# A change to a kernel

A Trainium2 kernel in Tile. Each change is traced through the code before it is run; then its result is given, and at the end why.

## The inputs

From the reference program:

~~~python
D_MODEL = 1024
BATCH = 1
SEQ = 2048
DEPTH = 1
DEC_BATCH = 8
DEC_SEQ = 16
PAST_LEN = 1024
CHUNK = 64
D_CONV = D_MODEL // 2
D_ATTN = D_MODEL - D_CONV
N_HEADS = 8
HEAD_DIM = D_ATTN // N_HEADS
CONV_WIDTH = 31
D_FF = -(-8 * D_MODEL // (3 * 256)) * 256
IN_COLS = 2 * D_CONV + 3 * D_ATTN + N_HEADS
Q_BLOCK = 128
EPS = 1e-6
NEG_INF = -1e30
kernel_name = 'hybrid_conformer_conv_fox_adaln_step'
_drawn_inputs = setup_inputs
def setup_inputs(seed: int = 0) -> dict:
    key = jax.random.key(seed)
    ks = jax.random.split(key, 24)
    def nrm(k, shape, scale):
        return jax.random.normal(k, shape, jnp.float32) * scale
    L = DEPTH
    return {
        'x_prompt': nrm(ks[0], (BATCH, SEQ, D_MODEL), 1.0),
        'x_sample': nrm(ks[1], (DEC_BATCH, DEC_SEQ, D_MODEL), 1.0),
        'cache_k': nrm(ks[2], (L, DEC_BATCH, PAST_LEN, N_HEADS, HEAD_DIM), 1.0),
        'cache_v': nrm(ks[3], (L, DEC_BATCH, PAST_LEN, N_HEADS, HEAD_DIM), 1.0),
        'cache_logf': jax.nn.log_sigmoid(2.0 + nrm(ks[4], (L, DEC_BATCH, PAST_LEN, N_HEADS), 1.0)),
        'state_conv': nrm(ks[5], (L, DEC_BATCH, CONV_WIDTH - 1, D_CONV), 0.5),
        'c_prompt': nrm(ks[6], (BATCH, D_MODEL), 1.0),
        'c_sample': nrm(ks[7], (DEC_BATCH, D_MODEL), 1.0),
        'w_ada': nrm(ks[8], (L, D_MODEL, 6 * D_MODEL), D_MODEL ** -0.5),
        'b_ada': nrm(ks[9], (L, 6 * D_MODEL), 0.02),
        'norm1_g': 1.0 + nrm(ks[10], (L, D_MODEL), 0.02),
        'w_in': nrm(ks[11], (L, D_MODEL, IN_COLS), D_MODEL ** -0.5),
        'b_f': 2.0 + nrm(ks[12], (L, N_HEADS), 0.5),
        'q_norm_g': 1.0 + nrm(ks[13], (L, N_HEADS, HEAD_DIM), 0.02),
        'k_norm_g': 1.0 + nrm(ks[14], (L, N_HEADS, HEAD_DIM), 0.02),
        'conv_w': nrm(ks[15], (L, CONV_WIDTH, D_CONV), CONV_WIDTH ** -0.5),
        'conv_b': nrm(ks[16], (L, D_CONV), 0.02),
        'conv_ln_g': 1.0 + nrm(ks[17], (L, D_CONV), 0.02),
        'conv_ln_b': nrm(ks[18], (L, D_CONV), 0.02),
        'w_out': nrm(ks[19], (L, D_MODEL, D_MODEL), D_MODEL ** -0.5),
        'norm2_g': 1.0 + nrm(ks[20], (L, D_MODEL), 0.02),
        'w_gate': nrm(ks[21], (L, D_MODEL, D_FF), D_MODEL ** -0.5),
        'w_up': nrm(ks[22], (L, D_MODEL, D_FF), D_MODEL ** -0.5),
        'w_down': nrm(ks[23], (L, D_FF, D_MODEL), D_FF ** -0.5),
    }
def setup_inputs(seed=0):
    import zlib
    import numpy as np
    out = dict(_drawn_inputs(seed))
    spreads = {}
    factors = {'norm1_g': 2.95,
     'q_norm_g': 8.0,
     'k_norm_g': 3.02,
     'conv_b': 6.087,
     'conv_ln_g': 8.0,
     'conv_ln_b': 8.0,
     'norm2_g': 4.48,
     'cache_logf': 2.792}
    for name, (base, spread) in spreads.items():
        noise = np.random.default_rng([zlib.crc32(name.encode()), seed]).standard_normal(out[name].shape)
        drawn = base * np.exp(spread * noise) if base else spread * noise
        out[name] = __import__('jax').numpy.asarray(drawn.astype(out[name].dtype))
    for name, factor in factors.items():
        out[name] = (out[name] * factor).astype(out[name].dtype)
    return out
~~~

## The kernel

This version passes the check below. Parts that the changes do not touch are left out, as marked.

~~~python
from contextlib import ExitStack, contextmanager
import concourse.bass as bass
import concourse.tile as tile
from concourse import mybir
F32 = mybir.dt.float32
F32R = mybir.dt.float32r
BF16 = mybir.dt.bfloat16
I32 = mybir.dt.int32
AF = mybir.ActivationFunctionType
ALU = mybir.AluOpType
AX = mybir.AxisListType
PSUM = bass.MemoryType.PSUM
DRAM = bass.MemoryType.DRAM
P = 128
D = 1024
CB = D // P
T = 2048
NTP = T // P
NT = NTP + 1
TT = NT * P
NS = 8
QS = 16
H = 8
HD = 64
NP = H // 2
PAST = 1024
DC = 512
CW = 31
HIST = CW - 1
FF = 2816
NF = FF // P
EPS = 1e-6
NEG = -1e30
NB = 384
BLOCKS1 = [(b, min(b + NB, TT)) for b in range(0, TT, NB)]
CHUNKS = [(0, 384), (384, 768), (768, 1152), (1152, 1536), (1536, 1920), (1920, 2048), (2048, 2176)]
HALVES = [(0, 368), (368, 736), (736, 1096), (1096, 1456), (1456, 1816), (1816, 2176)]
NW = 368
PAIRS = [(HALVES[i][0], HALVES[i][1] - HALVES[i][0]) for i in (0, 2, 4)]
KC = [(0, 4), (4, 8), (8, 11)]
QK_TAPS = 7.5
BANKS = {"u": 3, "cv": 2, "tr": 2, "ss": 1}
STEPS = [(p, qb) for p in range(NP) for qb in range(4)]
AHEAD = 32
LEAD = 48
FIRST = 2
BACK = 1.0
MAXIMA_BY, BACK_BY = 30, 100
PLAIN = {0: 0, 1: 1, 6: 3}
SUMS = {3: 0, 2: 1, 4: 2, 5: 3}
BANK8 = ("u", "cv", "tr", "u", "ss", "u", "cv", "tr")
OUT_ORDER = (4, 5, 6, 7, 0, 1, 2, 3)
AUX = 96
def f32(ap):
    return ap.bitcast(F32)
@contextmanager
def later(tc, by):
    tc.cur_priority += by
    try:
        yield
    finally:
        tc.cur_priority -= by
def weave(*items):
    live = [[g, max(1, n), 0] for g, n in items]
    while live:
        it = min(live, key=lambda x: (x[2] + 0.5) / x[1])
        try:
            next(it[0])
            it[2] += 1
        except StopIteration:
            live.remove(it)
def together(*gens):
    live = list(gens)
    while live:
        live = [g for g in live if next(g, 1) is None]
        if live:
            yield
def drain(gen):
    for _ in gen:
        pass
def newton_rsqrt(nc, y, t, v, steps, pin=lambda ins: None):
    for _ in range(steps):
        pin(nc.vector.scalar_tensor_tensor(t, y, -0.5, y, ALU.mult, ALU.mult))
        pin(nc.vector.tensor_tensor(t, t, v, ALU.mult))
        pin(nc.vector.scalar_tensor_tensor(y, t, 1.5, y, ALU.add, ALU.mult))
def rsqrt(nc, pool, v, tag):
    shape = list(v.shape)
    y = pool.tile(shape, F32, tag=tag + "y", name=tag + "y")
    t = pool.tile(shape, F32, tag=tag + "t", name=tag + "t")
    nc.vector.tensor_scalar(y.bitcast(I32), v.bitcast(I32), 1, None, ALU.arith_shift_right)
    nc.vector.tensor_scalar(y.bitcast(I32), y.bitcast(I32), -1, 0x5F3759DF, ALU.mult, ALU.add)
    newton_rsqrt(nc, y, t, v, 3)
    return y
def sample_view(ap):
    return ap.rearrange("p (s q) -> p s q", s=NS)
def per_stream(ap):
    return ap.unsqueeze(2).broadcast_to([P, NS, QS])
class Layer:
    def __init__(self, tc, a):
        self.tc, self.nc, self.a = tc, tc.nc, a
    def pool(self, name, bufs, **kw):
        return self.tc.tile_pool(name=name, bufs=bufs, reuse_waits="tile", **kw)
    def bank(self, tag, name, shape=(P, 512)):
        return self.ps.tile(list(shape), F32, tag=tag, name=name, bufs=BANKS[tag])
    def wide(self, name, dt=F32R, shape=(P, D)):
        return self.big.tile(list(shape), dt, tag="W", name=name)
    def pin(self, ins):
        if self.pinned is not None:
            self.after(ins, self.pinned)
        self.pinned = ins
    def tables(self, name, last):
        self.after(self.nc.scalar.preload_act_table_set(name), last)
    def after(self, ins, last):
        self.tc.add_manual_dep(
            ins.ins, last.ins.name,
            mybir.DependencyInfo(mybir.DependencyClass.NoSync, mybir.DependencyReason.DATA), reason="order")
    def run(self, stop=99):
# ... lines 118 to 120 left out
        with ExitStack() as ctx:
            d = self.dram = ctx.enter_context(tc.tile_pool(name="dram", bufs=1, space=DRAM))
# ... lines 123 to 126 left out
            self.h_d = d.tile([P, CB, 2, TT], F32, name="h_d")
            self.u_d = d.tile([P, 4, HIST + T], F32, name="u_d")
            self.y_d = d.tile([P, 4, TT], F32, name="y_d")
            self.q_d = d.tile([H, P, T], F32, name="q_d")
            self.k_d = d.tile([H, P + 2, T], F32, name="k_d")
            self.cat_d = d.tile([P, CB, TT], F32, name="cat_d")
            self.x1_d = d.tile([P, CB, TT], F32, name="x1_d")
            self.ht_d = d.tile([P, 3, 7, 4, NW], F32, name="ht_d")
            self.r_d = d.tile([len(HALVES), P, NW], F32, name="r_d")
            self.gt_d = d.tile([P, 3, 7, NF // 2, NW], F32, name="gt_d")
            self.sup_d = d.tile([NF, 4, P, 512], F32, name="sup_d")
            self.sdn_d = d.tile([3, 4, 4, P, 512], F32, name="sdn_d")
            self.bias_d = d.tile([4, NS * H, PAST // 4], F32, name="bias_d")
            self.biasn_d = d.tile([NS * H, QS], F32, name="biasn_d")
            self.qs_d = d.tile([P, NP, P], F32, name="qs_d")
            self.sum_d = d.tile([NP, 4, 4, 512], F32, name="sum_d")
            self.inv_d = d.tile([NP, 4, 2, 512], F32, name="inv_d")
# ... lines 144 to 160 left out
    def load_constants(self, later=False):
        nc, c, a = self.nc, self.cst, self.a
        def load(name, shape, pool=c):
            t = pool.tile(shape, F32, name=name)
            (nc.sync if later else nc.gpsimd).dma_start(t, a[name])
            return t
# ... lines 167 to 179 left out
        self.mod = [self.keep.tile([P, CB, 9], F32, name=f"mod{i}") for i in range(6)]
        self.logf = c.tile([P, NT, H], F32, name="logf")
        self.off = c.tile([P, 5, H], F32, name="off")
        self.ones = c.tile([P, P], F32, name="ones")
        nc.vector.memset(self.ones, 1.0)
        self.mean = c.tile([P, P], F32, name="mean")
        nc.vector.memset(self.mean, 1.0 / (32 * DC))
    def silu_c(self, sp):
        nc = self.nc
        cT = sp.tile([P, CB, 9], F32, name="cT", bufs=1)
        nc.sync.dma_start(cT, self.a["cT"])
        self.sT = self.cst.tile([P, CB, 32], F32, name="sT")
        nc.vector.memset(self.sT, 0.0)
        sg = sp.tile([P, CB, 9], F32, name="sgc", bufs=1)
        nc.scalar.activation(sg, cT, AF.Sigmoid)
        nc.vector.tensor_tensor(self.sT[:, :, 0:9], cT, sg, ALU.mult)
    def ada_load(self, i, c, ws):
        for v, w in zip(i, ws):
            self.nc.sync.dma_start(w, self.a["w_ada"][v * CB + c].rearrange("p k m -> p (k m)"))
        return ws
    def ada(self, i, c, ws, sp, pm):
# ... lines 201 to 206 left out
        m = sp.tile([P, 2 * P], F32, tag="mada", name="mada", bufs=1)
# ... lines 208 to 217 left out
    def ada_rest(self, sp):
        nc, a = self.nc, self.a
        for c in range(CB):
            pm = None
            for h in range(2):
                w = sp.tile([P, 4, 512], F32, tag="wa4", name="wa4", bufs=1)
# ... lines 224 to 230 left out
            m = sp.tile([P, 512], F32, tag="ma4", name="ma4", bufs=1)
# ... lines 232 to 241 left out
    def open_input(self):
        self.L, self.R, self.LC, self.RS = (ExitStack() for _ in range(4))
        self.cst = self.L.enter_context(self.pool(name="cst", bufs=1))
        self.lp = self.L.enter_context(self.pool(name="lp", bufs=1))
        self.cv = self.LC.enter_context(self.pool(name="conv", bufs=1))
        self.hp = self.R.enter_context(self.pool(name="hp", bufs=16, side="right"))
        self.stage = self.RS.enter_context(self.pool(name="stage", bufs=3, side="right"))
        self.nconv, self.conv, self.conv_done, self.credit, self.todo = 0, None, 0, 0, []
        self.lf_bank = "tr"
        self.uS = self.cv.tile([P, 4, NS, HIST + QS], F32, name="uS")
    def split(self, wp, c0, w, c, nm, lo_engine):
        nc = self.nc
        raw = self.stage.tile([P, D], F32, tag="st", name="wraw")
        nc.sync.dma_start(raw[:, :w], self.a["w_in"][c * P:(c + 1) * P, c0:c0 + w])
        hi, lo = ((wp.tile([P, w], F32R, name=f"{nm}{k}{c}") if wp else self.wide(f"{nm}{k}{c}")) for k in "hl")
        nc.scalar.activation(hi, raw[:, :w], AF.Copy)
        lo_engine.tensor_tensor(lo, raw[:, :w], f32(hi), ALU.subtract)
        return hi, lo
    def project_u_v(self, ctx):
# ... lines 261 to 266 left out
        def mm_u(pz, j, c, h, n):
            hi, lo = Wu[c]
            m = slice(j * P, (j + 1) * P)
            for k, (w, x) in enumerate(((hi, h[0]), (lo, h[0]), (hi, h[1]))):
                nc.tensor.matmul(pz[:, :n], w[:, m], x[:, :n], start=(c == 0 and k == 0), stop=(c == CB - 1 and k == 2))
        def gate(pa, pg, j, b0, b1):
            n, npr = b1 - b0, min(b1, T) - b0
            sg = sp.tile([P, NB], F32, tag="sg", name="sg")
            self.gated = nc.scalar.activation(sg[:, :n], pg[:, :n], AF.Sigmoid)
            u = sp.tile([P, NB], F32, tag="u", name="u")
            self.pin(nc.vector.tensor_tensor(u[:, :npr], pa[:, :npr], sg[:, :npr], ALU.mult))
            nc.sync.dma_start(self.u_d[:, j, HIST + b0:HIST + b0 + npr], u[:, :npr])
            if npr < n:
                self.pin(nc.vector.tensor_tensor(self.uS[:, j, :, HIST:], sample_view(pa[:, npr:n]), sample_view(sg[:, npr:n]), ALU.mult))
        def project_v(b0, b1, hs, done):
            for i, t in enumerate(range(b0 // P, b1 // P)):
                m = slice(i * P, (i + 1) * P)
                for half, (c0, c1) in enumerate(((0, 260), (260, 520))):
# ... lines 285 to 291 left out
                    v = sp.tile([P, 260], F32, tag="v", name="v")
# ... lines 293 to 300 left out
        def load(c):
            i = (0, 1)
            return self.ada_load(i, c, [self.wide("wada", F32) if c < 3 else ep.tile([P, D], F32, tag="wa", name="wada") for _ in i])
# ... lines 304 to 321 left out
        zero = sp.tile([P, 4, HIST], F32, tag="u", name="zero")
        nc.vector.memset(zero, 0.0)
        nc.sync.dma_start(self.u_d[:, :, 0:HIST], zero)
        bf = sp.tile([P, H], F32, name="bf", bufs=1)
# ... lines 326 to 336 left out
        for bi, (b0, b1) in enumerate(BLOCKS1):
# ... lines 338 to 347 left out
            if b1 == TT:
                self.Wqk = []
                for j in range(CB):
                    raw = stage.tile([P, D], F32, tag="st", name="wqraw")
# ... lines 352 to 365 left out
    def conv_state(self, xp):
        nc, a = self.nc, self.a
        raw = xp.tile([P, 4 * NS * HIST], F32, tag="st", name="straw")
        nc.sync.dma_start(raw, a["stT"])
        nc.gpsimd.tensor_copy(self.uS[:, :, :, 0:HIST].rearrange("p j s k -> p (j s) k"),
                              raw.rearrange("p (j k) -> p j k", k=HIST))
        out = xp.tile([P, 4 * NS, HIST], F32, tag="st", name="uout")
        nc.gpsimd.tensor_copy(out, self.uS[:, :, :, QS:].rearrange("p j s k -> p (j s) k"))
        nc.sync.dma_start(a["o_conv_s"], out.rearrange("p j k -> p (j k)"))
        nc.sync.dma_start(a["o_conv_p"], self.u_d[:, :, T:])
    def h_block(self, b0, b1, xp, sp, hp, ep=None):
# ... lines 377 to 379 left out
        ss = sp.tile([P, 4], F32, tag="ss", name="ss")
        for i in range(m):
            x = xp.tile([P, D], F32, tag="st", name="x") if xp else self.wide("x", F32)
# ... lines 383 to 385 left out
        r, t = (sp.tile([P, 4], F32, tag="rs" + k, name="rs" + k)[:, :m] for k in "yt")
# ... lines 387 to 396 left out
        for i in range(m):
            dg = sp.tile([P, P], F32, tag="dg", name="dg")
            nc.gpsimd.tensor_scalar(dg, self.ident, r[:, i:i + 1], 0.0, ALU.mult, ALU.add)
            nc.tensor.matmul(pr[:, i * P:(i + 1) * P], self.ones, dg, start=True, stop=True)
        R = sp.tile([P, NB], F32, tag="R", name="R")
        nc.scalar.copy(R[:, :n], pr[:, :n])
        yield
        for c in range(CB):
            hx = hp.tile([P, 2, NB], F32R, tag="hx", name="hx")
            hh, hl = hx[:, 0], hx[:, 1]
            h = (ep or hp).tile([P, NB], F32, tag="h", name="h", bufs=4 if ep else 3)
# ... lines 408 to 419 left out
    def project_q_k(self):
        tc, nc, a = self.tc, self.nc, self.a
        hp = self.hp
        W = self.Wqk
        raw = self.stage.tile([P, 4, P], F32, tag="st", name="constraw")
# ... lines 425 to 427 left out
        self.hsel = self.lp.tile([P, 2, P], F32R, name="hsel")
        nc.scalar.copy(self.hsel, raw[:, 0:2])
        self.masks = self.cst.tile([P, 3, P], F32R, name="masks")
# ... lines 431 to 436 left out
        def load(b0, b1):
            n = b1 - b0
            hs = []
            for c in range(CB):
                hx = hp.tile([P, 2, NB], F32R, tag="hx", name="hqx")
                nc.sync.dma_start(f32(hx[:, :, :n]), self.h_d[:, c, :, b0:b1])
                hs.append((hx[:, 0], hx[:, 1]))
            return hs
        def product(j, hs, n):
# ... lines 446 to 452 left out
            zs = zp.tile([P, NB], F32, tag="z", name="zs", bufs=13)
            nc.scalar.copy(zs[:, :n], z[:, :n])
            sq = zp.tile([P, NB], F32, tag="sq", name="sq", bufs=5)
            nc.scalar.activation(sq[:, :n], z[:, :n], AF.Square)
            return zs, sq
        def sums(ss, w, sqs, n):
            for g in range(NP):
                nc.tensor.matmul(ss[32 * g:32 * g + 32, :n], self.hsum[:, w, :], sqs[g][:, :n], start=(w == 0), stop=(w == 1),
                                 tile_position=(0, 32 * g))
        def finish(b0, b1, zs, ss, sqs, tag):
            n = b1 - b0
            sums(ss, 1, sqs, n)
            v = zp.tile([P, NB], F32, tag="v", name="rv", bufs=1)[:, :n]
            self.pin(nc.vector.tensor_scalar(v, ss[:, :n], 1.0 / HD, EPS, ALU.mult, ALU.add))
            y = zp.tile([P, NB], F32, tag="y", name="ry", bufs=1)[:, :n]
# ... lines 468 to 470 left out
            newton_rsqrt(nc, y, zp.tile([P, NB], F32, tag="t", name="rt", bufs=1)[:, :n], v, 1, self.pin)
            rh = zp.tile([P, NB], F32R, tag="rh", name="rh", bufs=1)[:, :n]
            nc.scalar.activation(rh, y, AF.Copy)
            yield
            X = zp.tile([P, NB], F32R, tag="X", name="X")
            self.pin(nc.vector.scalar_tensor_tensor(X[:, :n], f32(rh), self.himask[:, 0:1], y, ALU.mult, ALU.subtract))
            yield
            for g in range(NP):
                for w in range(2):
                    if w == 0 or 2 * n > 512:
                        bank, at = self.bank(tag, "R"), 0
                    R = bank[:, at:at + n]
# ... lines 483 to 485 left out
                    y = zp.tile([P, NB], F32, tag="qn", name="qn")
                    nc.vector.scalar_tensor_tensor(y[:, :n], zs[w][g][:, :n], self.gain[:, w, g:g + 1], R, ALU.mult, ALU.mult)
                    parts = zp.tile([P, 2, NB], F32R, tag="qp", name="qp")
# ... lines 489 to 523 left out
    def log_forget(self, t0, t1, sp):
# ... lines 525 to 527 left out
        e, d, z, r = (sp.tile([P, 32], F32, tag="lf" + i, name="lf" + i, bufs=1)[:, :n] for i in "edzr")
# ... lines 529 to 553 left out
        sums = sp.tile([P, 2, 4, H], F32, tag="lfs", name="lfs", bufs=1)
# ... lines 555 to 565 left out
        hi = sp.tile([P, 4, H], F32R, tag="lfh", name="lfh", bufs=1)
        parts = sp.tile([P, 2, 4, H], F32, tag="lfp", name="lfp", bufs=1)
# ... lines 568 to 573 left out
        ct = sp.tile([64, P], F32, tag="lft", name="lft", bufs=1)
        nc.scalar.copy(ct, pt[:64, :])
        for w in range(2):
            for i in range(4):
                r0 = (w * 4 + i) * H
                nc.sync.dma_start(self.k_d[:, P + w, (t0 + i) * P:(t0 + i + 1) * P], ct[r0:r0 + H, :])
    def parts(self, taps, done):
        self.conv_part(taps, done)
        for g in self.todo[:]:
            if next(g, 1):
                self.todo.remove(g)
    def conv_part(self, taps, done):
        self.credit = min(self.credit, 1) + taps
        while self.credit > 0:
            if self.conv is None:
                if self.nconv == len(CHUNKS) or CHUNKS[self.nconv][1] > done:
                    return
                self.conv = self.conv_taps(self.nconv)
                self.nconv += 1
            c0, c1 = CHUNKS[self.nconv - 1]
            self.credit -= (c1 - c0 + P) / (NB + P)
            if next(self.conv, 1):
                self.conv = None
    def conv_taps(self, ch):
# ... lines 598 to 601 left out
        for jp in range(2):
            js = slice(2 * jp, 2 * jp + 2)
            cu = cv.tile([P, 2, HIST + NB], F32, tag="cu", name="cu", bufs=3)
# ... lines 605 to 607 left out
            def shaped(ap):
                return ap[:, :n] if prompt else sample_view(ap[:, :n])
            if c1 <= 1920:
                acc = [shaped(self.bank("cv", "cv")) for _ in range(2)]
            else:
                at = cv.tile([P, 2, NB], F32, tag="ca", name="ca")
# ... lines 614 to 627 left out
    def conv_norm(self, ch, sp, bank, lane):
# ... lines 629 to 631 left out
        def tile(name, shape=(P, 256), k=""):
            return sp.tile(list(shape), F32, tag=name + lane + k, name=name)
# ... lines 634 to 637 left out
        def channel_mean(src):
            for j in range(4):
                self.pe(bank[32 * j:32 * j + 32, :n], self.ones[:, 0:32], src[j], start=True, stop=True, tile_position=(0, 32 * j))
            yield
            m = tile("cm")
            self.copy(m[:, :n], bank[:, :n])
            yield
            self.pe(bank[:, :n], self.mean, m[:, :n], start=True, stop=True)
            yield
# ... lines 647 to 681 left out
    def operands(self):
        nc, a = self.nc, self.a
        self.Z = [self.cst.tile([P, P], F32, name=f"Z_{i}") for i in range(2)]
        aux = {}
        for k, r, v in (("v", slice(AUX, AUX + 1), -1.0), ("t", slice(HD, HD + 2), 1.0)):
            aux[k] = self.lp.tile([P, P], F32, name="aux" + k)
            nc.gpsimd.memset(aux[k], 0.0)
            nc.gpsimd.memset(aux[k][r], v)
        def operand(name, k=None):
            t = self.wide(name, shape=(P, 2, 512))
            if k:
                nc.scalar.copy(t[HD:P].rearrange("r h (x c) -> r (h x) c", c=P), aux[k][HD:P].unsqueeze(1).broadcast_to([HD, 8, P]))
            return t
        self.K1, self.K2, self.Q2 = [None] * 6, [None] * 6, [None] * 4
# ... lines 696 to 698 left out
        self.M = [self.lp.tile([P, 8, 4], F32, name=f"M_{i}") for i in range(2)]
        self.maxima_of_all = self.score_maxima()
        yield from self.take(self.maxima_of_all, AHEAD)
    def attention(self, ctx):
        nc, a = self.nc, self.a
# ... lines 704 to 710 left out
        self.Vt = [self.akp.tile([P, 4, P], F32, name=f"V{i}") for i in range(5)]
        self.four = self.akp.tile([P, P], F32, name="four")
# ... lines 713 to 718 left out
        self.last_lane = None
        nback, done, units, scored = 226, 0, 0, AHEAD
        total = sum(8 * (qb + 1) for _, qb in STEPS)
        self.V = {}
        first = self.load(0)
        drain(first)
        for n, (p, qb) in enumerate(STEPS):
            parts = [(self.attend(p, qb, n), 8 * (qb + 1))]
            if n + 1 < len(STEPS):
                parts.append((self.load(n + 1), 4))
            if n == 0:
                parts.append((self.last_parts(), 12))
            if n + 1 == len(STEPS):
                parts.append((self.first_weights(), 16))
            units += 8 * (qb + 1)
            k = units + LEAD - scored
            parts.append((self.take(self.maxima_of_all, k, MAXIMA_BY), k))
            scored += k
            if n >= FIRST:
                k = int(nback * (units - quiet) / (total - quiet) / BACK) + 1 - done
                parts.append((self.take(back, k, BACK_BY), k))
                done += k
            else:
                quiet = units
            weave(*parts)
        drain(back)
        for g in range(NP):
            nc.sync.dma_start(self.cat_d[:, 4 + g, T:], self.catS[:, g].rearrange("p s q -> p (s q)"))
    def take(self, gen, k, by=0):
        for _ in range(k):
            with later(self.tc, by):
                end = next(gen, 1)
            if end:
                return
            yield
    def first_weights(self):
        for _ in range(7):
            yield
        for c in OUT_ORDER[:4]:
            self.Wout[c] = hi, lo = self.wide("woh"), self.wide("wol")
            for i in range(2):
                t = slice(512 * i, 512 * i + 512)
                raw = self.awk.tile([P, 512], F32, tag="raw", name="raw")
                self.nc.sync.dma_start(raw, self.a["w_out"][c * P:(c + 1) * P, t])
                self.parts_of(hi[:, t], lo[:, t], raw, self.nc.vector)
                yield
    def last_parts(self):
        while self.todo:
            self.parts(0, TT)
            yield
    def background(self):
# ... lines 770 to 773 left out
        with self.pool(name="cn", bufs=1) as cn:
            def lane(i):
                for ch in range(i, 9, 2):
                    while ch >= 6 and self.conv_done < TT:
                        yield
                    yield from self.conv_norm(ch, cn, halves[i], str(i))
# ... lines 780 to 789 left out
    def keys(self, p):
        nc = self.nc
        K1, K2s = [], []
        for kb in range(4):
            t = slice(kb * 512, kb * 512 + 512)
            K2 = self.K2[(4 * p + kb) % 6]
            rows = self.k_d[2 * p:2 * p + 2, :, t].rearrange("h r t -> r h t")
# ... lines 797 to 802 left out
    def load(self, n):
        nc = self.nc
        p, qb = STEPS[n]
        yield
        t = slice(qb * 512, qb * 512 + 512)
        Q1 = self.awk.tile([P, 2, 512], F32R, tag="Q1", name="Q1")
        nc.sync.dma_start(f32(Q1), self.q_d[2 * p:2 * p + 2, :, t].rearrange("h r t -> r h t"))
        self.Q1[n] = Q1
        v = self.Vt[n % 5]
        nc.sync.dma_start(v, self.a["o_v"][t].rearrange("(t p) e -> p t e", p=P)[:, :, p * P:(p + 1) * P])
        self.V.setdefault(p, []).append(v)
    def score_maxima(self):
        nc = self.nc
        self.mx, self.nscore, self.last_product = [], 0, None
        spread = None
        for n, (p, qb) in enumerate(STEPS):
# ... lines 819 to 823 left out
            if n < 2:
                nc.gpsimd.memset(Z, 0.0)
            t = slice(qb * 512, qb * 512 + 512)
            nc.sync.dma_start(f32(Q2[0:HD]), self.q_d[2 * p:2 * p + 2, 0:HD, t].rearrange("h r t -> r h t"))
            for i in range(8):
                h, j = i // 4, i % 4
                for kb in range(qb + 1):
                    diag = kb == qb
                    w = (j + 1) * P if diag else 512
                    mx = self.bank("cv", "mx")
                    self.mx.append(nc.tensor.matmul(mx[:, :w], Q2[0:AUX, h, j * P:(j + 1) * P], K2[kb][0:AUX, h, :w], start=True, stop=not diag))
                    if self.last_product:
                        self.after(self.mx[-1], self.last_product)
                    if diag:
                        nc.tensor.matmul(mx[:, w - P:w], self.masks[:, 2], self.masks[:, 0], start=False, stop=True)
                    self.last_max = nc.vector.tensor_reduce(M[:, i, kb:kb + 1], mx[:, :w], AX.X, ALU.max)
                    if spread and i * (qb + 1) + kb == 3:
                        self.spread_maxima(*spread)
                    yield 0
# ... lines 843 to 845 left out
    def spread_maxima(self, Z, Q2):
        nc, r = self.nc, slice(AUX, AUX + 8)
        pz = self.bank("cv", "pz", (P, P))
        nc.tensor.transpose(pz, Z, self.ident)
        m = self.lp.tile([P, P], F32R, tag="mrow", name="mrow", bufs=1)
        nc.vector.tensor_copy(m[r], pz[r])
        for i in range(8):
            nc.sync.dma_start(f32(Q2[AUX:AUX + 1, i // 4, i % 4 * P:(i % 4 + 1) * P]), f32(m[AUX + i:AUX + i + 1]))
    def attend(self, p, qb, n):
# ... lines 855 to 857 left out
        nkt = 4 * qb + 4
        z, held, acc, started = [], [], [], set()
        def add_up(terms, last=False):
            if not started:
                z.append(self.bank("tr", "sm"))
            behind = self.last_product
            for i, (g, o, x) in enumerate(terms):
                self.last_product = nc.tensor.matmul(z[1][32 * g:32 * g + 32, o:], self.ones[:, 0:32], x[:, o:], start=(g not in started),
                                                     stop=last and g not in [t[0] for t in terms[i + 1:]], tile_position=(0, 32 * g))
                self.after(self.last_product, behind)
                started.add(g)
        def values(kt, off, es):
            if kt == 0:
                z.append(self.bank("tr", "pv"))
            for h in range(2):
                product = nc.tensor.matmul(z[0][HD * h:HD * h + HD, off:], V[kt // 4][:, kt % 4, HD * h:HD * h + HD], es[h][:, off:],
                                           start=(kt == 0), stop=(kt == nkt - 1), tile_position=(0, HD * h))
                if h == 0:
                    self.after(product, self.last_s)
            self.last_product = product
            d = kt - 4 * qb
            if d < 0:
                if kt == 0:
                    held.extend(es)
                elif kt == 1:
                    acc.extend(wk.tile([P, 512], F32, tag="acc", name="sums", bufs=4) for h in range(2))
                if kt:
                    self.last_add = nc.gpsimd.tensor_tensor(acc[0], es[0], acc[0] if kt > 1 else held[0], ALU.add)
                    self.late(nc.vector.tensor_tensor, self.last_max)(acc[1], es[1], acc[1] if kt > 1 else held[1], ALU.add)
                return
            if d == 0:
                held[:] = [(h, 0, x) for h, x in enumerate(acc)]
            part = 2 * (d % 3 == 0 if qb else 0)
            held.extend((part + h, off, es[h]) for h in range(2))
            if d == 3:
                zc = wk.tile([P, 512], F32, tag="zc", name="zc")
                self.last_exp = nc.scalar.copy(zc, z[0])
                add_up(held, True)
                self.end_of_step(p, qb, zc, z[1])
            elif d == 1:
                n = 4 if qb else 2
                add_up(held[:n])
                del held[:n]
        for kt in range(nkt):
            off = max(0, kt - 4 * qb) * P
            kb, sl = kt // 4, slice(kt % 4 * P, kt % 4 * P + P)
            diag = kt >= 4 * qb
            es = []
            for h in range(2):
                s = self.bank("u", "s")
                first = nc.tensor.matmul(s[:, off:], K1[kb][:, h, sl], Q1[:, h, off:], start=True, stop=False)
                at = min(self.nscore + min(16 + 4 * self.nscore // 9, 42), len(self.mx) - 1)
                self.after(first, self.mx[at])
                if self.last_product:
                    self.after(first, self.last_product)
                self.nscore += 1
                self.last_s = nc.tensor.matmul(s[:, off:], K2[kb][:, h, sl], Q2[:, h, off:], start=False, stop=not diag)
                if diag:
                    self.last_s = nc.tensor.matmul(s[:, off:off + P], self.masks[:, 2], self.masks[:, 1], start=False, stop=True)
                e = wk.tile([P, 512], F32, tag="e", name="e", bufs=14)
                self.last_piece = nc.scalar.activation(e[:, off:], s[:, off:], AF.Exp)
                es.append(e)
                if h:
                    self.waiting.append((values, kt, off, es))
                    if len(self.waiting) > 2:
                        self.next_values()
                while self.due and self.nscore >= self.due[0][0]:
                    self.due.pop(0)[1]()
                yield
        if n + 1 == len(STEPS):
            while self.waiting:
                self.next_values()
    def next_values(self):
        values, *x = self.waiting.pop(0)
        values(*x)
    def end_of_step(self, p, qb, zc, sums):
        nc, wk = self.nc, self.awk
        parts = 2 if qb else 1
        r = slice(0, 64 * parts)
        sm = wk.tile([P, 512], F32, tag="sm", name="sm", bufs=1)
        self.last_exp = nc.scalar.copy(sm[r], sums[r])
        cat = self.cat_d[:, 4 + p, qb * 512:(qb + 1) * 512]
        R = wk.tile([P, 512], F32, tag="R", name="aR", bufs=1)
        if (p, qb) == STEPS[-1]:
            spread = self.bank("ss", "R")
            nc.tensor.matmul(spread, self.four, sm, start=True, stop=True)
            nc.vector.reciprocal(R, spread)
            nc.vector.tensor_tensor(zc, zc, R, ALU.mult)
            nc.gpsimd.dma_start(cat, zc)
            return
        for i in range(2 * parts):
            nc.sync.dma_start(self.sum_d[p, qb, i:i + 1], sm[32 * i:32 * i + 1])
        w = wk.tile([P, 2, 2, 4], F32, tag="inv", name="inv")
        def load():
            nc.sync.dma_start(w[:, 0:parts], self.sum_d[p, qb, 0:2 * parts].rearrange("(k h) (a c) -> a k h c", h=2, c=4))
        def invert():
            if qb:
                self.after(nc.vector.tensor_tensor(w[:, 0], w[:, 0], w[:, 1], ALU.add), self.last_max)
            self.after(nc.vector.reciprocal(w[:, 0], w[:, 0]), self.last_max)
            nc.sync.dma_start(self.inv_d[p, qb].rearrange("h (a c) -> a h c", c=4), w[:, 0])
        def back():
            for h in range(2):
                nc.sync.dma_start(R[HD * h:HD * h + HD], self.inv_d[p, qb, h:h + 1].broadcast_to([HD, 512]))
        def divide():
            self.after(nc.vector.tensor_tensor(zc, zc, R, ALU.mult), self.last_max)
            nc.sync.dma_start(cat, zc)
        self.due += [(self.nscore + k, f) for k, f in ((3, load), (8, invert), (13, back), (20, divide))]
    def late(self, op, last):
        def issue(*args, **kw):
            ins = op(*args, **kw)
            self.after(ins, last)
            return ins
        return issue
    def in_turn(self, ins):
        if self.last_lane:
            self.after(ins, self.last_lane)
        self.last_lane = ins
        return ins
    def pe(self, *args, **kw):
        return self.in_turn(self.late(self.nc.tensor.matmul, self.last_s)(*args, **kw))
    def flip(self, *args):
        return self.in_turn(self.late(self.nc.tensor.transpose, self.last_s)(*args))
    def act(self, *args, **kw):
        return self.late(self.nc.scalar.activation, self.last_piece)(*args, **kw)
    def copy(self, *args):
        return self.late(self.nc.scalar.copy, self.last_piece)(*args)
    def dve(self, name, *args, **kw):
        return self.late(getattr(self.nc.vector, name), self.last_max)(*args, **kw)
    def gp(self, *args):
        return self.late(self.nc.gpsimd.tensor_tensor, self.last_add)(*args)
    def sample_setup(self, bank):
        nc, a, sm = self.nc, self.a, self.smp
        self.Qbd = sm.tile([P, NP, NS, 2, QS], F32, name="Qbd")
        bias = sm.tile([P, PAST + NP * QS], F32, tag="S", name="bias", bufs=2)
        self.maskS = sm.tile([P, QS], F32, name="maskS")
        self.catS = sm.tile([P, NP, NS, QS], F32, name="catS")
        lf = self.smc.tile([P, 8, NS * H], F32, tag="kc", name="lfc", bufs=3)
        nc.sync.dma_start(lf, a["clfT"])
        tri = sm.tile([P, P], F32, tag="ob", name="tri2")
        nc.sync.dma_start(tri, a["tri_s"])
        sel = sm.tile([P, NS + QS], F32, name="sel")
        nc.sync.dma_start(sel, a["sel"])
        nc.sync.dma_start(self.maskS, a["maskS"])
        qS = sm.tile([P, PAST + NP * QS], F32, tag="S", name="qS", bufs=2)[:, :NP * P].rearrange("p (g t) -> p g t", g=NP)
        nc.sync.dma_start(qS, self.qs_d)
        self.En = sm.tile([32, NP, 32], F32, name="En")
        nc.gpsimd.memset(self.En, 0.0)
        self.fold = sm.tile([P, 32], F32, name="fold")
# ... lines 1006 to 1012 left out
        for h in range(2):
            o = slice(HD * h, HD * h + HD)
            nc.vector.tensor_copy(self.Qbd[o, :, :, h, :], qS[o].rearrange("p g (s q) -> p g s q", s=NS))
            yield
# ... lines 1017 to 1021 left out
        suf = sm.tile([P, 8], F32, name="suf")
# ... lines 1023 to 1035 left out
        lm = sm.tile([P, NS, H], F32, name="lm")
# ... lines 1037 to 1053 left out
    def next_keys(self, i):
        if i < 2 * NS:
            kt = self.smc.tile([P, NP, 512], F32, tag="kc", name="kc", bufs=3)
            self.nc.sync.dma_start(kt, self.a["kcT"][i // 2, :, :, i % 2 * 512:i % 2 * 512 + 512])
            self.kc.append(kt)
    def next_bias(self, b):
        if b < NS:
            S = self.smp.tile([P, PAST + NP * QS], F32, tag="S", name="S", bufs=2)
# ... lines 1062 to 1070 left out
            kS = self.smp.tile([P, NP, QS], F32, tag="kS", name="kS", bufs=2)
            self.nc.sync.dma_start(kS, self.a["o_k"][:, :, T + b * QS:T + (b + 1) * QS].rearrange("g p t -> p g t"))
            self.S.append((S, kS))
    def next_values_of(self, b):
        if b < NS:
            vs = []
            for c in range(2):
                v = self.smc.tile([P, 4, DC], F32, tag="vc", name="vc")
                self.nc.sync.dma_start(v, self.a["vc"][b, c * 512:c * 512 + 512].rearrange("(t p) e -> p t e", p=P))
                vs.append(v)
            vn = self.smp.tile([QS, DC], F32, tag="vn", name="vn")
            self.nc.sync.dma_start(vn, self.a["o_v"][T + b * QS:T + (b + 1) * QS, :])
            self.vs = vs, vn
# ... lines 1084 to 1087 left out
        def q(g):
            return self.Qbd[:, g, b].rearrange("p h q -> p (h q)")
# ... lines 1090 to 1111 left out
    def sample_values(self, b, bank):
        sm = self.smp
        S, Sn = self.scored
        vs, vn = self.vs
        mx = sm.tile([P, NP, 5], F32, tag="mx", name="mx")
        nm = sm.tile([P, NP], F32, tag="nm", name="nm")
        rs = sm.tile([P, NP], F32, tag="rsx", name="rsx")
        self.dve("tensor_reduce", mx[:, :, 0], S[:, :PAST].rearrange("p (g k) -> p g k", g=NP), AX.X, ALU.max)
        self.dve("tensor_reduce", mx[:32, :, 4], Sn, AX.X, ALU.max)
        for j in range(1, 4):
            self.dve("tensor_copy", mx[:32, :, j], mx[32 * j:32 * j + 32, :, 0])
        self.dve("tensor_reduce", nm[:32], mx[:32], AX.X, ALU.max, negate=True)
        for j in range(1, 4):
            self.dve("tensor_copy", nm[32 * j:32 * j + 32], nm[:32])
# ... lines 1126 to 1134 left out
        rn = sm.tile([32, NP], F32, tag="rn", name="rn")
        parts = sm.tile([P, NP, 32], F32, tag="ob", name="parts")
        self.dve("tensor_reduce", rn, self.En[:, :, :QS], AX.X, ALU.add)
        self.dve("tensor_tensor", rs[:32], rs[:32], rn, ALU.add)
        self.gp(parts, self.fold.unsqueeze(1).broadcast_to([P, NP, 32]), rs.unsqueeze(2).broadcast_to([P, NP, 32]), ALU.mult)
        ST = sm.tile([P, NP, 8, 32], F32, tag="ST", name="ST")
        EnT = sm.tile([32, NP, 32], F32, tag="EnT", name="EnT")
# ... lines 1142 to 1146 left out
        for kt in range(9):
            for g in range(NP):
                r = slice(32 * g, 32 * g + 32)
                e = slice(g * P, (g + 1) * P)
                lhs, rhs = (ST[:, g, kt], vs[kt // 4][:, kt % 4, e]) if kt < 8 else (EnT[:QS, g], vn[:, e])
                self.pe(o[r, :], lhs, rhs, start=(kt == 0), stop=(kt == 8), tile_position=(0, 32 * g))
        self.pe(den, parts.rearrange("p g r -> p (g r)"), self.ones[:, 0:1], start=True, stop=True)
        self.next_values_of(b + 1)
        yield
        ob = sm.tile([P, P], F32, tag="ob", name="ob")
        rd = sm.tile([P, 1], F32, tag="rd", name="rd")
# ... lines 1158 to 1166 left out
    def out_projection(self, stop):
        self.L.close()
        with ExitStack() as c0:
            self.rings(c0)
            with ExitStack() as c1:
                self.project_out(c1)
            self.LB.close()
            self.grow(c0)
            with ExitStack() as c1:
                self.ffn_up(c1)
            with ExitStack() as c1:
                self.ffn_down(c1)
    def accumulators(self):
        return [self.bank(t, "acc") for t in ("u", "u", "u", "cv", "cv", "tr", "tr", "ss")]
    def accumulate(self, acc, terms, n, first, last):
        for j, z in enumerate(acc):
            m = slice(j * P, (j + 1) * P)
            for i, (hi, lo, yh, yl) in enumerate(terms):
                for k, (w, y) in enumerate(((hi, yh), (lo, yh), (hi, yl))):
                    self.nc.tensor.matmul(z[:, :n], w[:, m], y, start=(first and i == 0 and k == 0),
                                          stop=(last and i == len(terms) - 1 and k == 2))
    def scaled_add(self, z, v, j, x, b0, b1):
        nc = self.nc
        n, npr = b1 - b0, min(b1, T) - b0
        m = self.mod[v][:, j, :]
        nc.vector.scalar_tensor_tensor(x[:, :npr], z[:, :npr], m[:, 0:1], x[:, :npr], ALU.mult, ALU.add)
        if npr < n:
            zv, xv = sample_view(z[:, npr:n]), sample_view(x[:, npr:n])
            nc.vector.tensor_tensor(zv, zv, per_stream(m[:, 1:9]), ALU.mult)
            nc.vector.tensor_tensor(xv, xv, zv, ALU.add)
    def parts_of(self, hi, lo, raw, engine):
        copy = self.nc.scalar.activation(hi, raw, AF.Copy)
        engine.tensor_tensor(lo, raw, f32(hi), ALU.subtract)
        return copy
    def split_rows(self, hi, lo, src, ring, tag):
        for i in range(2):
            t = slice(512 * i, 512 * i + 512)
            raw = ring.tile([P, 512], F32, tag=tag, name="raw")
            self.queued(self.nc.sync.dma_start(raw, src[:, t]))
            self.parts_of(hi[:, t], lo[:, t], raw, self.nc.vector)
    def queued(self, ins):
        if self.last_load is not None:
            self.after(ins, self.last_load)
        self.last_load = ins
    def project_out(self, ctx):
# ... lines 1212 to 1215 left out
        W = self.Wout
        pending, first = None, []
        for bi, (b0, b1) in enumerate(HALVES):
# ... lines 1219 to 1221 left out
            for i, c in enumerate(OUT_ORDER):
# ... lines 1223 to 1225 left out
                raw = cp.tile([P, NW], F32, tag="cr", name="cr", bufs=4)[:, :n]
                hl = cp.tile([P, NW], F32R, tag="cl", name="cl")[:, :n]
                hh = cp.tile([P, NW], F32R, tag="ch", name="ch")[:, :n]
# ... lines 1229 to 1240 left out
            ssum = sp.tile([P, NW], F32, tag="ssum", name="ssum", bufs=2)
            for j in range(CB):
                x = sp.tile([P, NW], F32, tag="x", name="xo", bufs=20)
# ... lines 1244 to 1251 left out
                else:
                    sq = sp.tile([P, NW], F32, tag="sq", name="sqo", bufs=2)
# ... lines 1254 to 1266 left out
    def root(self, ssum, n, sp, out):
# ... lines 1268 to 1272 left out
        v, r, t = (sp.tile([P, 4], F32, tag=k, name="o" + k)[:m] for k in "vrt")
# ... lines 1274 to 1277 left out
        dg = [sp.tile([P, NW // 4], F32, tag="dg", name="odg", bufs=4)[:m, :m] for _ in range(4)]
# ... lines 1279 to 1284 left out
        R = sp.tile([P, NW], F32, tag="R", name="oR", bufs=2)
# ... lines 1286 to 1288 left out
    def norm(self, p, pool, x1, R):
        nc = self.nc
        b, n = PAIRS[p]
        for k in range(CB // 2):
# ... lines 1293 to 1308 left out
            t2 = pool.tile([P, NW], F32, tag="t2", name="ot2", bufs=1)
            self.right_sides(self.ht_d[:, p], k, n, *xs, xs[0], t2, xs[1])
            yield
    def norms(self, pool):
        nc = self.nc
        for p in range(1, len(PAIRS)):
            b, n = PAIRS[p]
            R = []
            for h in range(2):
                s = pool.tile([P, NW], F32, tag="ns", name="ns", bufs=1)
# ... lines 1319 to 1321 left out
            def x1(j, h):
                x = pool.tile([P, NW], F32, tag="nx", name="nx", bufs=4)
                nc.sync.dma_start(x[:, :n], self.x1_d[:, j, b + h * n:b + h * n + n])
                return x
            yield from self.norm(p, pool, x1, R)
            self.normed += 1
    def right_sides(self, dst, k, n, b11, b21, b12, b22, t1, t2, t4):
        nc = self.nc
        for q, t, x, y in ((3, t1, b12, b11), (5, b22, None, None), (4, b12, b22, b12), (2, t2, b22, t1), (6, t4, b21, t2)):
            if x is not None:
                nc.vector.tensor_tensor(t[:, :n], x[:, :n], y[:, :n], ALU.subtract)
            nc.sync.dma_start(dst[:, q, k, :n], t[:, :n])
    def rings(self, ctx):
# ... lines 1335 to 1339 left out
        self.spread = ones, mean, ident = [cp.tile([P, k], F32, name=f"sp{i}") for i, k in enumerate((P, 2, P))]
# ... lines 1341 to 1349 left out
    def grow(self, ctx):
        for k, n, side in (("W", 4, "right"), ("T", 16, "right"), ("R", 3, None), ("T", 5, None)):
            self.slots(ctx, k, n, side)
    def slots(self, ctx, kind, n, side=None):
        pool = ctx.enter_context(self.pool(name=f"{kind}{len(self.ring[kind])}", bufs=1, **({"side": side} if side else {})))
        self.ring[kind] += [(pool, f"{kind}{len(self.ring[kind]) + i}") for i in range(n)]
    def slot(self, kind):
        pool, tag = self.ring[kind][self.count[kind] % len(self.ring[kind])]
        self.count[kind] += 1
        shape, dt = {"T": ([P, 2, NW], F32R), "W": ([P, 2, 512], F32R), "R": ([P, 512], F32)}[kind]
        return pool.tile(shape, dt, tag=tag, name="r" + kind)
    def pump(self):
        for k, made, gen in (("W", self.W, self.next_w), ("T", self.T, self.next_t)):
            while len(made) < self.used[k] + len(self.ring[k]) and next(gen, None):
                pass
    def rights(self):
        for src, n in ((self.ht_d, 4), (self.gt_d, NF // 2)):
            for p, (_, w) in enumerate(PAIRS):
                while p >= self.normed:
                    yield 0
                for q in range(7):
                    for k in range(n):
                        raw = self.tr.tile([P, NW], F32, tag="raw", name="traw")[:, :w]
# ... lines 1373 to 1377 left out
    def load_w(self, src):
        t = self.slot("R")[:, :src.shape[-1]]
        load = self.nc.sync.dma_start(t, src)
        if self.last_load is not None:
            self.after(load, self.last_load)
        return t
    def sums(self, S, src, A, q):
        nc = self.nc
        def get(i):
            if i not in A:
                A[i] = self.load_w(src[i])
            return A[i]
        def put(q, x, y, op):
            t = self.slot("R")[:, :src[0].shape[-1]]
            nc.vector.tensor_tensor(t, x, y, op)
            nc.sync.dma_start(S[SUMS[q]], t)
            A["S", q] = t
# ... lines 1395 to 1404 left out
    def up_quarters(self, f):
        return ([self.a[nm][f][:, 4 * h:4 * h + 4].rearrange("p c m -> p (c m)") for nm in ("w_gate", "w_up") for h in range(2)],
                [self.sup_d[f, i] for i in range(4)])
    def down_quarters(self, j, c):
        k0, k1 = KC[c]
        return ([self.a["w_down"][h, m][:, k0:k1].rearrange("p c m -> p (c m)") for m in (j, 4 + j) for h in range(2)],
                [self.sdn_d[c, j, i][:, :(k1 - k0) * P] for i in range(4)])
    def weights(self):
        def split(raw):
            t = self.slot("W")
            w = raw.shape[-1]
            self.parts_of(t[:, 0, :w], t[:, 1, :w], raw, self.nc.vector)
            self.W.append(t)
        def kept(A, S, q):
            return self.load_w(A[PLAIN[q]] if q in PLAIN else S[SUMS[q]])
        for p in range(len(PAIRS)):
            for f in range(0, NF, 2):
                Q = [(*self.up_quarters(f + u), {}) for u in range(2)]
# ... lines 1423 to 1432 left out
    def down_sums(self):
        for c in range(len(KC)):
            for j in range(4):
                A, S = self.down_quarters(j, c)
                held = {}
                for q in SUMS:
                    if q != 3:
                        self.sums(S, A, held, q)
                yield
    def product(self, p, n, at, evac, last):
# ... lines 1443 to 1446 left out
        for k in range(n):
            W = self.W[self.used["W"] + k // 4]
# ... lines 1449 to 1457 left out
    def ffn_up(self, ctx):
# ... lines 1459 to 1461 left out
        def tile(k, w, bufs):
            return sp.tile([P, NW], F32, tag="e" + k, name="e" + k, bufs=bufs)[:, :w]
# ... lines 1464 to 1490 left out
        at = 0
        for p, (_, w) in enumerate(PAIRS):
            for f in range(0, NF, 2):
                E = [{}, {}]
# ... lines 1495 to 1506 left out
        self.at = at
    def ffn_down(self, ctx):
        nc, a = self.nc, self.a
        sp = ctx.enter_context(self.pool(name="dsp", bufs=4))
        add = nc.vector.tensor_tensor
        def tile(k, w, bufs=4):
            return sp.tile([P, NW], F32, tag="d" + k, name="d" + k, bufs=bufs)[:, :w]
        def out(p, m, half, z):
            b, w = PAIRS[p]
            b += half * w
            x = tile("x", w, 6)
            nc.sync.dma_start(x, self.x1_d[:, m, b:b + w])
            self.scaled_add(z, 5, m, x, b, b + w)
            nc.sync.dma_start(a["y"][:, m, b:b + w], x)
# ... lines 1521 to 1546 left out
        for p, (_, w) in enumerate(PAIRS):
            E = [{} for _ in range(4)]
# ... lines 1549 to 1552 left out
TCK = {"schedule_with_timeline_sim": True}
_OUTS = {
# ... lines 1555 to 1560 left out
    def c(x):
        return np.ascontiguousarray(x)
# ... lines 1563 to 1565 left out
    def cols(w):
        return c(w.reshape(CB, P, -1, P).transpose(2, 1, 0, 3))
# ... lines 1568 to 1608 left out
def host_outputs(r):
    import numpy as np
    y = r["y"].transpose(2, 1, 0).reshape(TT, D)
    k = r["o_k"].reshape(H, HD, TT).transpose(2, 0, 1)
    v = r["o_v"].reshape(TT, H, HD)
    f = r["o_f"].transpose(1, 0, 2).reshape(TT, H)
    cp = r["o_conv_p"].transpose(2, 1, 0).reshape(1, 1, HIST, DC)
    cs = r["o_conv_s"].reshape(P, 4, NS, HIST).transpose(2, 3, 1, 0).reshape(1, NS, HIST, DC)
    out = (y[:T].reshape(1, T, D), y[T:].reshape(NS, QS, D),
           k[:T].reshape(1, 1, T, H, HD), v[:T].reshape(1, 1, T, H, HD), f[:T].reshape(1, 1, T, H), cp,
           k[T:].reshape(1, NS, QS, H, HD), v[T:].reshape(1, NS, QS, H, HD), f[T:].reshape(1, NS, QS, H), cs)
    return tuple(np.ascontiguousarray(o) for o in out)
def kernel(**inputs):
    import concourse.bacc as _bacc
    from concourse.bass_utils import run_bass_kernel_spmd as _run
    nc = _bacc.Bacc("TRN2", target_bir_lowering=False, num_devices=1)
    arrays = host_layout(inputs)
    aps = {n: nc.dram_tensor(n, v.shape, mybir.dt.from_np(v.dtype), kind="ExternalInput").ap() for n, v in arrays.items()}
    for n, shape in _OUTS.items():
        aps[n] = nc.dram_tensor(n, shape, F32, kind="ExternalOutput").ap()
    with tile.TileContext(nc, **TCK) as tc:
        Layer(tc, aps).run()
    r = _run(nc, [arrays], core_ids=[0])
    return host_outputs(r.results[0])
~~~

## The check

Each version is built for the chip and then run in the instruction-level simulator with its race detector on. The run must end, and the outputs must be finite and agree with the reference within bounds. A version can fail by a data race, a semaphore race, a deadlock, NaN or inf, wrong values, a read of memory that it has not written, or a refusal by the build. The simulator fills memory that was never written with NaN and refuses most reads of bytes that still belong to an earlier tile. Tile gives a tile its slot at its first write; tiles of one tag take their slots in the order in which the code first writes them, while other ready work may be reordered; a deadlock over slots is found when the kernel is built.

## Change 1, to the kernel above

~~~diff
--- before.py
+++ after.py
@@ -887,7 +887,7 @@
                 return
             if d == 0:
                 held[:] = [(h, 0, x) for h, x in enumerate(acc)]
-            part = 2 * (d % 3 == 0 if qb else 0)
+            part = 2 * (d != 1 and qb > 0)
             held.extend((part + h, off, es[h]) for h in range(2))
             if d == 3:
                 zc = wk.tile([P, 512], F32, tag="zc", name="zc")
@@ -906,7 +906,7 @@
             for h in range(2):
                 s = self.bank("u", "s")
                 first = nc.tensor.matmul(s[:, off:], K1[kb][:, h, sl], Q1[:, h, off:], start=True, stop=False)
-                at = min(self.nscore + min(16 + 4 * self.nscore // 9, 42), len(self.mx) - 1)
+                at = min(self.nscore + AHEAD + min(self.nscore // 5, 10), len(self.mx) - 1)
                 self.after(first, self.mx[at])
                 if self.last_product:
                     self.after(first, self.last_product)
~~~

### Trace

1. The hunks.
   - Hunk 1, in `values`: `part` for diagonal tiles. For qb > 0 and d = 0, 1, 2, 3 it was 2, 0, 0, 2 and is now 2, 0, 2, 2. It selects the row group `g` of the "sm" bank (tag "tr") at partitions 32*g.
   - Hunk 2, in `attend`: `at`, the index into `self.mx` of the maxima product that a score product is placed behind on TensorE. No tile, tag or shape changes. `AHEAD` is the module constant 32.

2. Hunk 1, types and qb = 0. `d != 1 and qb > 0` gives a bool, so `2 * (...)` is 0 or 2. For qb = 0 it is always 0, as before: groups 0 and 1 only, with `parts = 1` and `r = slice(0, 64)` in `end_of_step`. Tiles with d < 0 return earlier and never see the line.

3. Hunk 1, qb > 0. Does each group's opening matmul still cover all 512 columns?
   - d = 0: `held[:] = [(h, 0, x) ...]` gives (0,0), (1,0); then part 2 adds (2,0), (3,0).
   - d = 1 adds (0,128), (1,128), then `add_up(held[:4])` issues the first four with `start=(g not in started)` true and offset 0.
   - The remainder is (0,128), (1,128). d = 2 adds (2,256), (3,256), and d = 3 adds (2,384), (3,384).
   - Every later term finds its group in `started`, so start is false and it accumulates on columns already opened.

   The Trainium skill's PSUM page puts the written-bits clear at bank times 32-partition quadrant; the four groups occupy four quadrants, so one start does not disturb another group.

4. Stop flags in the last call. Terms in order are g = 0, 1, 2, 3, 2, 3. `g not in [t[0] for t in terms[i + 1:]]` gives stop true for 0 and 1, false for the first 2 and 3, true for the final 2 and 3. Each group closes once, on its last term.

5. Is the denominator unchanged in value? Head h's total is group h plus group 2+h. `invert` forms `w[:, 0] + w[:, 1]` when qb is nonzero, where `load` fetched rows 0 to 3 as k = part, h = head. Moving d = 2 from group h to 2+h preserves the sum up to rounding. The last step uses `self.four`, whose fill is left out; groups 2 and 3 already carried d = 0 and d = 3 there, so it has to include them for the starting kernel to pass.

6. Do the exponent tiles live longer? Tag "e" has 14 buffers. The d = 0 tiles are still read in the d = 1 call, and d = 1, 2, 3 tiles in the d = 3 call. The same number of matmuls reads them, at the same points.

7. Hunk 2, index range. `operands` takes AHEAD = 32 maxima, each appending one matmul before its `yield 0`, so the length is at least 32 when the first score is traced.
   - nscore = 0: old 16; new min(32, len-1), hence 31 or 32.
   - nscore = 25: old offset 16 + 11 = 27; new 32 + 5 = 37.
   - nscore = 50: old 38; new 42. From 59 on both are 42.
   - Near the end `len(self.mx) - 1` clips. No index leaves the list.

8. Can the stricter edge form a cycle? `self.mx[at]` is always traced before `first`. That product itself is placed behind a `last_product` traced earlier still, where one is set. So the explicit edge points backward.

   What about slots? A product in "cv" waits for the reduction of an older "cv" tile; that `tensor_reduce` is traced straight after its product, before the yield, and needs no later score. The pz tile of `spread_maxima` is also read by `tensor_copy` before a yield. The body of `conv_taps` is partly left out; the printed test takes "cv" banks only for `c1 <= 1920`. Nothing printed makes such a bank's release depend on a later score. The first score needs mx[31], traced in `operands`, before the weave starts.

9. Could Q2 or K2 be overwritten too early? Step sizes are 8, 16, 24, 32, so the first reuse of `Q2[0]` (four tiles) is at maxima index 80. With offset at most 42, a score tied to index 80 has nscore at least 38, past step 0. The weave counts, LEAD and trace order are untouched, so Tile sees the same reads and writes and sets the same data waits. The edge is NoSync between two TensorE instructions, and matmuls complete in program order per the TensorE page.

10. Weighing. Hunk 1 redistributes addends between two groups that are added afterwards; hunk 2 delays early scores behind more maxima. The riskiest new access is the d = 2 matmul into groups 2 and 3 at offset 256; `add_up(held[:n])` with n = 4 opened both over all columns. The remaining risk is a slot cycle through unprinted lines at step 0. The forecast is a pass.

Verdict before the run: it passes the check (chance of passing: 91 in 100).

### Result

The version passed the check. It also gave the right result on a Trainium2 chip.

## Why change 1 passed

A near version read memory that it had not written, or went out of bounds:

~~~text
RuntimeError: Attempt to read data for psum tensor sm_7294 (id: 297) accessed memory that's potentially conflicting with
  - R_7090 (line 104, 
~~~

From that version to this one:

~~~diff
--- before.py
+++ after.py
@@ -888,5 +888,5 @@
             if d == 0:
                 held[:] = [(h, 0, x) for h, x in enumerate(acc)]
-            part = 2 * (d != 1 if qb else d % 2)
+            part = 2 * (d != 1 and qb > 0)
             held.extend((part + h, off, es[h]) for h in range(2))
             if d == 3:
@@ -896,6 +896,7 @@
                 self.end_of_step(p, qb, zc, z[1])
             elif d == 1:
-                add_up(held[:4])
-                del held[:4]
+                n = 4 if qb else 2
+                add_up(held[:n])
+                del held[:n]
         for kt in range(nkt):
             off = max(0, kt - 4 * qb) * P
@@ -932,6 +933,8 @@
     def end_of_step(self, p, qb, zc, sums):
         nc, wk = self.nc, self.awk
+        parts = 2 if qb else 1
+        r = slice(0, 64 * parts)
         sm = wk.tile([P, 512], F32, tag="sm", name="sm", bufs=1)
-        self.last_exp = nc.scalar.copy(sm, sums)
+        self.last_exp = nc.scalar.copy(sm[r], sums[r])
         cat = self.cat_d[:, 4 + p, qb * 512:(qb + 1) * 512]
         R = wk.tile([P, 512], F32, tag="R", name="aR", bufs=1)
@@ -943,11 +946,12 @@
             nc.gpsimd.dma_start(cat, zc)
             return
-        for i in range(4):
+        for i in range(2 * parts):
             nc.sync.dma_start(self.sum_d[p, qb, i:i + 1], sm[32 * i:32 * i + 1])
         w = wk.tile([P, 2, 2, 4], F32, tag="inv", name="inv")
         def load():
-            nc.sync.dma_start(w, self.sum_d[p, qb].rearrange("(k h) (a c) -> a k h c", h=2, c=4))
+            nc.sync.dma_start(w[:, 0:parts], self.sum_d[p, qb, 0:2 * parts].rearrange("(k h) (a c) -> a k h c", h=2, c=4))
         def invert():
-            self.after(nc.vector.tensor_tensor(w[:, 0], w[:, 0], w[:, 1], ALU.add), self.last_max)
+            if qb:
+                self.after(nc.vector.tensor_tensor(w[:, 0], w[:, 0], w[:, 1], ALU.add), self.last_max)
             self.after(nc.vector.reciprocal(w[:, 0], w[:, 0]), self.last_max)
             nc.sync.dma_start(self.inv_d[p, qb].rearrange("h (a c) -> a h c", c=4), w[:, 0])
~~~

The change could most easily break where a quadrant group of the "sm" bank is read in columns that no matmul opened. For qb > 0, d = 0 carries offset 0 and part 2, so `add_up(held[:n])` with n = 4 opens groups 0 to 3 over all 512 columns; the later terms at 128, 256 and 384 accumulate. For qb = 0 the rule `d != 1 and qb > 0` keeps part 0: only groups 0 and 1 are opened, at offset 0, and `nc.scalar.copy(sm[r], sums[r])` reads only partitions 0 to 63.

The near version differs at qb = 0: `d != 1 if qb else d % 2` sent d = 1 and d = 3 to groups 2 and 3, whose first matmul began at column 128. Columns 0 to 127 of partitions 64 to 127 were never written by "sm", yet `nc.scalar.copy(sm, sums)` read the whole bank. The message names a read of psum tensor `sm_7294` conflicting with `R_7090`; that R is likely an earlier tile of `finish` in the same bank, though its tag is not printed. The deciding rule, that most reads of bytes that still belong to an earlier tile are refused, comes from the message and the check. The near version on a chip: not run.

The trace in hindsight. The forecast was right. Step 3 decided it, with step 2: groups 2 and 3 open at offset 0 for qb > 0 and are neither used nor read at qb = 0.

Step 8 is false in "The first score needs mx[31], traced in `operands`, before the weave starts." In the weave, `take` goes first (0.5/24 against 0.5/8 for `attend`), so by the printed lines `self.mx` holds 33 entries and the first score is tied to mx[32]. It is still traced earlier.

The meaning of `self.four` in step 5, the conv lines in step 8 and the Q2 rotation in step 9 rested on left-out lines; the pass settles that none of them broke this build or run.

To carry over. When partial sums are redistributed over quadrant groups of one PSUM bank, check for each case (here qb = 0 and qb > 0) that in every group each column that the evacuating copy reads is written by some matmul, or that the copy leaves that group out.
